# A change to a kernel

A Trainium2 kernel in raw Bass. Each change is traced through the code before it is run; then its result is given, and at the end why.

## The inputs

From the reference program:

~~~python
D_MODEL = 1024
BATCH = 1
SEQ = 256
DEPTH = 1
CTX_LEN = 256
GRID_W = 64
D_MIX = 1024
HEAD_DIM = 64
N_Q_HEADS = 8
N_KV_HEADS = 2
Q_PER_KV = N_Q_HEADS // N_KV_HEADS
D_ATTN = N_Q_HEADS * HEAD_DIM
D_KV = N_KV_HEADS * HEAD_DIM
N_GM_GROUPS = 8
GM_GROUP_DIM = 64
D_GM = N_GM_GROUPS * GM_GROUP_DIM
CHUNK = 128
Q_BLOCK = 128
D_IN = D_ATTN + 2 * D_KV + 2 * D_GM
ROPE_THETA = 10000.0
N_EXPERTS = 16
CAPACITY_FACTOR = 2
EXPERT_FF = 2048
EPS = 1e-6
FF_HALF = 2816
F_GROUPS = 4
F_GROUP_DIM = 128
F_WIDTH = F_GROUPS * F_GROUP_DIM
M_HEADS = 4
M_HEAD_DIM = 256
M_WIDTH = M_HEADS * M_HEAD_DIM
CONV_K = 3
N_ADA = 9
COL_F = 0
COL_Q = COL_F + F_WIDTH
COL_K = COL_Q + M_WIDTH
COL_V = COL_K + M_WIDTH
COL_O = COL_V + M_WIDTH
COL_GATES = COL_O + M_WIDTH
COL_BR = COL_GATES + 4 * M_HEADS
IN_WIDTH = COL_BR + 2 * D_MODEL
DEPTH_3 = 2
N_META = 16
N_MIXERS = 2
RMS_EPS = 1e-6
MLA_HEADS = 8
QK_NOPE = 128
QK_ROPE = 64
V_HEAD = 128
Q_LORA = 384
KV_LORA = 256
ROPE_BASE = 10000.0
def setup_inputs(seed=0):
    out = dict(first_inputs(seed))
    for name, value in second_inputs(seed + 1).items():
        if name != "x":
            out[name + "_2"] = value
    for name, value in third_inputs(seed + 2).items():
        if name != "x":
            out[name + "_3"] = value
    return out
def setup_inputs(seed=0):
    import zlib
    import numpy as np
    out = dict(_drawn_inputs(seed))
    spreads = {}
    factors = {'q_gain': 8.0,
     'k_gain': 8.0,
     'v_gain': 3.889,
     'b_s': 4.027,
     'conv_b_2': 8.0,
     'a_norm_g_3': 8.0,
     'a_q_norm_g_3': 8.0,
     'a_kv_norm_g_3': 8.0,
     'b_norm_g_3': 41.22,
     'b_conv_b_3': 55.306,
     'b_b_rg_3': 64.0,
     'b_b_ig_3': 64.0,
     'final_norm_g_3': 169.095}
    for name, (base, spread) in spreads.items():
        noise = np.random.default_rng([zlib.crc32(name.encode()), seed]).standard_normal(out[name].shape)
        drawn = base * np.exp(spread * noise) if base else spread * noise
        out[name] = __import__('jax').numpy.asarray(drawn.astype(out[name].dtype))
    for name, factor in factors.items():
        out[name] = (out[name] * factor).astype(out[name].dtype)
    return out
~~~

## The kernel

This version passes the check below. Parts that the changes do not touch are left out, as marked.

~~~python
from contextlib import ExitStack
import numpy as np
import concourse.bass as bass
from concourse import mybir
F32 = mybir.dt.float32
F32R = mybir.dt.float32r
ALU = mybir.AluOpType
ACT = mybir.ActivationFunctionType
AX = mybir.AxisListType.X
D = 1024
NSLOT = 6
BIG = 13200
# ... lines 13 to 37 left out
def build(nc, I, out, dbg=None):
# ... lines 39 to 41 left out
def _build(nc, I, out, ctx, dbg):
    def sb(name, shape, dt=F32):
        return ctx.enter_context(nc.sbuf_tensor(name, shape, dt))
# ... lines 45 to 48 left out
    HH = sb("HH", [128, 8, 512], F32R)
    HL = sb("HL", [128, 8, 512], F32R)
    WB = sb("WB", [128, 2, 2, 2048], F32R)
    RB = sb("RB", [128, 2, 2, 512], F32R)
# ... lines 53 to 57 left out
    mcol1 = sb("mcol1", [128, 48, 2])
    mcol2 = sb("mcol2", [128, 72, 2])
    AB = sb("AB", [128, 64])
    BO = sb("BO", [128, 36])
    st = sb("st", [128, 64])
    PB = [ctx.enter_context(nc.psum_tensor(f"pb{i}", [128, 512], F32)) for i in range(8)]
# ... lines 64 to 67 left out
    def wait(e, toks):
        for t in toks:
            if t is None:
                continue
            s, n, key = t
            if waited[e].get(key, 0) < n:
                eng[e].wait_ge(s, n)
                waited[e][key] = n
# ... lines 76 to 79 left out
    def last(e):
        return (esem[e], count[e], e) if count[e] else None
    def V(name, *args, w=(), **kw):
        wait("v", [last("v"), *w])
        return done("v", name(*args, **kw))
    def A(out_, in_, func, w=(), **kw):
        wait("a", [last("a"), *w])
        return done("a", nc.scalar.activation(out_, in_, func, **kw))
    def G(name, *args, w=(), **kw):
        wait("g", [last("g"), *w])
        return done("g", name(*args, **kw))
    def mm(o, l, r, start=True, stop=True, w=(), inc=False):
        wait("t", w)
        i = nc.tensor.matmul(o, l, r, start=start, stop=stop)
        return done("t", i) if inc else None
    def tp(o, in_, w=(), inc=False):
        n = in_.shape[0]
        wait("t", w)
        i = nc.tensor.transpose(o, in_, ident[0:n, 0:n])
        return done("t", i) if inc else None
    ve = nc.vector
    tt, ts, stt, cp = ve.tensor_tensor, ve.tensor_scalar, ve.scalar_tensor_tensor, ve.tensor_copy
    nload = [0]
    stores = []
    def store(dst, src, w):
        wait("s", w)
        s = sem(f"st{len(stores)}")
        nc.sync.dma_start(dst, src).then_inc(s, 16)
        stores.append(s)
        return (s, 16, f"st{len(stores)}")
    def dump(name, ap, w):
        if dbg is not None and name in dbg:
            t = store(dbg[name], ap, w)
            wait("v", [t])
            wait("a", [t])
    def load_once(dst, src):
        nload[0] += 1
        s = sem(f"ld{nload[0]}")
        nc.sync.dma_start(dst, src).then_inc(s, 16)
# ... lines 119 to 125 left out
    def load(src, n, pat=None, parts=128, **dims):
# ... lines 127 to 130 left out
        if slot_last[i] is not None:
            wait("s", slot_last[i].free)
# ... lines 133 to 136 left out
        nc.sync.dma_start(s.ap, src).then_inc(slot_sem[i], 16)
# ... lines 138 to 142 left out
    def scratch():
# ... lines 144 to 150 left out
        if slot_last[i] is not None:
            for e in "va":
                wait(e, [*slot_last[i].free, slot_last[i].tok])
# ... lines 154 to 159 left out
    class Stream:
# ... lines 161 to 165 left out
        def ahead(self):
            if self.n == len(self.specs):
                return
            src, n, pat, dims = self.specs[self.n]
# ... lines 170 to 178 left out
            for (x, y) in ((0, m), (m, n)):
                ta = A(WB[:, b, 0, x:y], flat[:, x:y], ACT.Copy, w=[s.tok, wb_free[b]])
                tv = V(tt, WB[:, b, 1, x:y], flat[:, x:y], WB[:, b, 0, x:y].bitcast(F32), ALU.subtract,
# ... lines 182 to 202 left out
        mm(o, l[0], r[0], start, False, w=w)
        mm(o, l[0], r[1], False, False)
        return mm(o, l[1], r[0], False, stop, inc=inc)
    rbn = [0]
    rb_free = [None, None]
    def halves(x, n, w):
        b = rbn[0] % 2
        rbn[0] += 1
        ta = A(RB[:, b, 0, 0:n], x, ACT.Copy, w=[*w, rb_free[b]])
        tv = V(tt, RB[:, b, 1, 0:n], x, RB[:, b, 0, 0:n].bitcast(F32), ALU.subtract, w=[ta, *w, rb_free[b]])
        return b, (RB[:, b, 0, 0:n], RB[:, b, 1, 0:n]), [ta, tv]
    bank = [None] * 8
    def barrier():
        return [last(e) for e in "vagt"]
    def join():
        a, v, t = last("a"), last("v"), last("t")
        wait("v", [a, t])
        wait("a", [v, t])
    def barrier_all():
        b = barrier()
        for e in "vagt":
            wait(e, b)
# ... lines 225 to 233 left out
    ident = k("ident")
    ones = k("ones")
    def col(name, i=0, n=1):
        return cols[:, CO[name] + i:CO[name] + i + n]
    def arena(start=0):
        at = [start]
        def take(*shape, parts=128):
            n = 1
            for s in shape:
                n *= s
            ap = big[0:parts, at[0]:at[0] + n]
            at[0] += n
            assert at[0] <= BIG, at[0]
            if len(shape) == 2:
                ap = ap.rearrange("p (a b) -> p a b", a=shape[0])
            elif len(shape) == 3:
                ap = ap.rearrange("p (a b c) -> p a b c", a=shape[0], b=shape[1])
            return ap
        return take
    for e in "vagt":
        wait(e, [t_k, t_cols])
    wait("a", [V(ve.memset, st[:], 1.0)])
# ... lines 256 to 265 left out
    def rstd_of(base, n, d, t, eps=1e-6, src=None, dst=None, parts=128):
        s = st[0:parts, base:base + n] if src is None else src
        t = V(ts, s, s, 1.0 / d, eps, ALU.mult, ALU.add, w=[t])
        t = A(s, s, ACT.Sqrt, w=[t])
        return V(ve.reciprocal, s, s, w=[t])
    def transposed(tiles, regions, xn, w, ready, f32=None, both=True):
        c0, c1 = regions[0][0], regions[-1][1]
        late = None
# ... lines 274 to 287 stand in the diff
                if late:
                    late()
# ... lines 290 to 295 stand in the diff
        return t2
# ... lines 297 to 302 stand in the diff
            if i % 2 == 0:
                ready.append(V(ts, xn(i)[0:n, :], ap, st[0:n, r:r + 1], None, ALU.mult, w=w))
            else:
                ready.append(A(xn(i)[0:n, :], ap, ACT.Copy, scale=st[0:n, r:r + 1], w=w))
        return ready
    def modulated_T(tiles, regions, xn, w, f32=None, both=True):
        ready = scaled(tiles, xn, w)
        return transposed(tiles, regions, xn, [last("t")], ready, f32, both)
    def gemv(w_dram, which, bname, nchunk, mcol, acc):
        for nb in range((nchunk + 3) // 4):
# ... lines 313 to 323 left out
            for j in range(q):
# ... lines 325 to 328 left out
                bank[acc] = V(tt, mcol[:, c:c + 4, :], PB[acc][:, 0:8].rearrange("p (i c) -> p i c", c=2),
                              col(bname, c, 4)[:, :, None].to_broadcast([128, 4, 2]), ALU.add, w=[e])
                wait("t", [bank[acc]])
            yield
    def run(g):
        for _ in g:
            pass
# ... lines 336 to 348 stand in the diff
        V(tt, t1[1], x2, sin, ALU.mult)
        V(tt, dst1, t1[0], t1[1], ALU.subtract)
        V(tt, t1[0], x1, sin, ALU.mult)
        V(tt, t1[1], x2, cos, ALU.mult)
        return V(tt, dst2, t1[0], t1[1], ALU.add)
    only = dbg.get("only") if dbg else None
    def XT(kk, c, n=128):
        wait("t", xt_tok[kk])
        return HH[:, kk, c:c + n], HL[:, kk, c:c + n]
    def both(*gens):
        gens = list(gens)
        while gens:
            for g in list(gens):
                try:
                    next(g)
                except StopIteration:
                    gens.remove(g)
# ... lines 366 to 392 left out
    S = Stream()
# ... lines 394 to 397 left out
    s_3 = S.add(rows2(I["a_w_in_3"][0], 0, 704) + [cols256(I["a_w_in_3"][0], 704 + 256 * p) for p in range(4)]
# ... lines 399 to 402 left out
    def first():
# ... lines 404 to 406 left out
        wait("t", [t])
        take = arena()
        xn = take(4, D)
        tl = [(X[:, i, :], 128, i, 128 * i) for i in range(4)]
        t = rstd([(X[:, i, :], 128) for i in range(4)], 0, D, w=[t_x, t_c], junk=xn[:, 0, :])
        ready = scaled(tl, lambda i: xn[:, i, :], [t])
        g1 = gemv(I["w_mod"][0], 0, "b_mod", 12, mcol1, 7)
# ... lines 414 to 419 stand in the diff
        join()
        def vectors():
            yield from g1
            yield from gemv(I["w_ada_2"][0], 1, "b_ada_2", 18, mcol2, 7)
        g2 = vectors()
        take = arena()
# ... lines 426 to 428 left out
        wait("s", ready)
# ... lines 430 to 473 left out
        s1, s2 = take(256), take(256)
        pr = [[take(512), take(512)] for _ in range(2)]
        pT = [take(4, 256), take(4, 256)]
        junk = pT[0].rearrange("p a b -> p (a b)")
        for i in range(4):
            n0 = 0 if i < 2 else 512
            nh = 10 if i < 2 else 2
            src = qkv[:, i, n0:640]
            dst = nrm[:, n0:640]
# ... lines 483 to 504 left out
            else:
                e = tp(PB[3][:, 0:128], nrm[:, 512:640], w=[t, bank[3]], inc=True)
                wait("v", [e])
# ... lines 508 to 512 left out
        def scores(h):
            pl, r = h % 4, 64 * (h // 4)
            for i in range(2):
                e = mm(PB[i][:, :], qT[r:r + 64, pl, 128 * i:128 * i + 128], kT[r:r + 64, :], w=[t_q, bank[i]], inc=True)
                mx, p = st[:, 32 + i:33 + i], pr[h % 2][i]
                V(ve.tensor_reduce, mx, PB[i][:, :], AX, ALU.max, w=[e])
                t = V(ts, mx, mx, -0.125, None, ALU.mult)
                bank[i] = A(p, PB[i][:, :], ACT.Exp, bias=mx, scale=0.125, accum_out=st[:, 34 + i:35 + i], w=[t, soft[h - 2] if h > 1 else None])
                V(ve.reciprocal, st[:, 36 + i:37 + i], st[:, 34 + i:35 + i], w=[bank[i]])
                t = V(ts, p, p, st[:, 36 + i:37 + i], None, ALU.mult)
            return t
        def values(h, t):
            for i in range(2):
                for s_ in range(4):
                    e = tp(PB[2 + i][:, 128 * s_:128 * s_ + 128], pr[h % 2][i][:, 128 * s_:128 * s_ + 128], w=[t, bank[2 + i]], inc=True)
                bank[2 + i] = A(pT[h % 2][:, :, 128 * i:128 * i + 128], PB[2 + i][:, :].rearrange("p (s t) -> p s t", s=4),
                                ACT.Copy, w=[e])
            soft[h] = e
            steps(g2, 4)
            b = 4 + h % 2
            ro = 64 * (h % 2)
            for s_ in range(4):
                e = mm(PB[b][ro:ro + 64, 0:256], qkv[:, s_, 640 + 64 * (h // 4):704 + 64 * (h // 4)], pT[h % 2][:, s_, :],
                       s_ == 0, s_ == 3, w=[bank[3], bank[b]], inc=s_ == 3)
            ta = A(HH[ro:ro + 64, h // 2, 0:256], PB[b][ro:ro + 64, 0:256], ACT.Copy, w=[e, t_proj])
            bank[b] = V(tt, HL[ro:ro + 64, h // 2, 0:256], PB[b][ro:ro + 64, 0:256], HH[ro:ro + 64, h // 2, 0:256].bitcast(F32),
                        ALU.subtract, w=[ta])
# ... lines 540 to 563 left out
        for h in range(8):
            t2 = scores(h + 1) if h < 7 else None
            values(h, t)
            t = t2
            steps(gg, 1)
        run(gg)
        run(g2)
        ws.free = [last("t")]
        gains.free = [last("v")]
        t_mix = [last("v"), last("a")]
# ... lines 574 to 580 stand in the diff
                kk = 2 * q + a
                for i in range(2):
                    for j in range(2):
                        b = 2 * i + j + 4
                        e = mm3(PB[b][:, :], XT(kk, 128 * i), (w_.H[:, a, 512 * j:512 * j + 512], w_.L[:, a, 512 * j:512 * j + 512]),
                                kk == 0, kk == 7, w=[*w_.toks[a], *t_mix, bank[b]], inc=i + j == 2)
            S.done(8 + q, e)
        tmp = pr[0][0]
# ... lines 589 to 596 left out
        gT = big[:, 0:4096].rearrange("p (e t) -> p e t", e=16)
        take = arena()
        xn = take(2, D)
# ... lines 600 to 603 left out
        take = arena(4096)
# ... lines 605 to 621 left out
        mx = st[:, 8:10]
        V(ve.tensor_reduce, mx, lg, AX, ALU.max, w=[e])
        t = V(tt, aff, lg, mx[:, :, None].to_broadcast([128, 2, 16]), ALU.subtract)
        bank[4] = t
        t = A(aff, aff, ACT.Exp, w=[t])
        V(ve.tensor_reduce, mx, aff, AX, ALU.add, w=[t])
# ... lines 628 to 632 left out
        bank[4] = V(cp, rT, PB[4][0:16, 0:256], w=[e])
        cur = rT
        for r in range(4):
            V(ve.max, m8, cur)
            V(ve.match_replace, rW, m8, cur, -1.0)
            cur = rW
# ... lines 639 to 644 left out
        bank[4] = V(cp, slotT, PB[4][:, 0:32].rearrange("p (i e) -> p i e", i=2), w=[e])
# ... lines 646 to 648 left out
        wait("t", [t_pos])
        for kk in range(8):
# ... lines 651 to 655 left out
        wait("a", [e])
# ... lines 657 to 670 left out
        wait("t", [last("v"), last("a")])
        wait("v", [last("t"), last("a")])
        wait("a", [last("t"), last("v")])
# ... lines 674 to 687 left out
        for x in range(16):
# ... lines 689 to 723 left out
            if x == 4:
                t_g = row_of(tmp_row, mcol1[:, 40:48, 0], sil[1], [last("t"), last("a")])
# ... lines 726 to 741 left out
    def halves_of(x, h, l, w):
        ta = A(h, x, ACT.Copy, w=w)
        return V(tt, l, x, h.bitcast(F32), ALU.subtract, w=[ta, *w])
# ... lines 745 to 747 left out
        for i, (g, ch, which) in enumerate(((0, 1, 0), (0, 1, 1), (2, 4, 0), (2, 4, 1), (4, 7, 0))):
# ... lines 749 to 762 left out
    def post(nt, G_, banks, tmp, e, t_g):
# ... lines 764 to 767 left out
        def root(i):
            V(tt, st[:, i:i + 1], st[:, 8 + 2 * i:9 + 2 * i], st[:, 9 + 2 * i:10 + 2 * i], ALU.add, w=[r[i]])
            rstd_of(i, 1, D, None)
        squares(0)
        for i in range(nt):
            if i + 1 < nt:
                squares(i + 1)
            root(i)
            for j in range(2):
# ... lines 777 to 782 stand in the diff
        hid = take(22, T)
        xn = hid.rearrange("p a b -> p (a b)")
        tmp = [take(512), take(512)]
# ... lines 786 to 792 stand in the diff
        t = rstd_x([(X[:, i, :], 128) for i in range(nn)], xn[:, 0:D])
        reg = []
        for z, p in enumerate(pre[:nn // 2]):
            reg.append((256 * z, 256 * z + 256, (lambda q, p=p: AB2[:, 8 * p + q:8 * p + q + 1]),
                        (lambda q, z=z: mcol2[:, sh * 8 + q, z:z + 1])))
# ... lines 798 to 803 stand in the diff
                w_ = S.get(s0 + 2 * p + q)
                for f in range(2):
                    b = bs + 2 * q + f
                    for kk in range(8):
                        e = mm3(PB[b][:, 0:T], (w_.H[:, kk, 128 * f:128 * f + 128], w_.L[:, kk, 128 * f:128 * f + 128]),
                                XT(kk, 0, T), kk == 0, kk == 7, w=[*w_.toks[kk // 4], bank[b]], inc=kk == 7)
                    if q == 0:
                        bank[b] = A(sl[f][:, 0:T], PB[b][:, 0:T], ACT.Silu, w=[e, sfree[f]])
                    else:
# ... lines 813 to 821 stand in the diff
            cur = nx
            if n < 21:
                nx = halves(hid[:, n + 1, :], T, [sfree[0], sfree[1]])
            b_, (h_, l_), tk = cur
            a = n % 2
            for i in range(nt):
                for j in range(2):
                    b = 2 * i + j
                    e = mm3(PB[b][:, :], (h_[:, 128 * i:128 * i + 128], l_[:, 128 * i:128 * i + 128]),
                            (w_.H[:, a, 512 * j:512 * j + 512], w_.L[:, a, 512 * j:512 * j + 512]), n == 0, n == 21,
                            w=[*w_.toks[a], *tk, bank[b]], inc=i == nt - 1 and j == 1)
            rb_free[b_] = e
            if a == 1:
# ... lines 835 to 841 stand in the diff
                A(cs[:, i, :, 0], col(l, 0, 8), ACT.Silu)
                A(cs[:, i, :, 1], col(c, 0, 8), ACT.Silu)
            wait("t", [last("a")])
            run(gemv(I["w_ada_2"][0], 1, "b_ada_2", 18, mcol2, 7))
            wait("s", [t_c])
            t_c2 = load_once(X[:, 2:4, :], I["ctx_2"].rearrange("a (t p) d -> p (a t) d", p=128))
            wait("v", [t_c2, t_x])
            wait("a", [t_c2, t_x])
# ... lines 850 to 856 left out
        dump("ffb", X[:, 0:2, :], [last("v")])
    def mixer():
        xn = big[:, 0:4096].rearrange("p (a b) -> p a b", a=4)
        m0, o0 = at["merge"], at["out"]
        t = rstd_x([(X[:, i, :], 128) for i in range(4)], xn[:, 0, :])
        modulated_T([(X[:, i, :], 128, 16 + i, 128 * i) for i in range(4)],
                    [(0, 256, lambda q: AB2[:, 16 + q:17 + q], lambda q: mcol2[:, 24 + q, 0:1]),
                     (256, 512, lambda q: AB2[:, 24 + q:25 + q], lambda q: mcol2[:, 24 + q, 1:2])],
# ... lines 865 to 877 stand in the diff
        so = take(2, 256)
        hs = take(2, 256)
        C = [take(2, 257) for _ in range(2)]
        inter = [take(257) for _ in range(2)]
# ... lines 882 to 893 left out
        w_ = S.get(s_mix)
        for kk in range(8):
# ... lines 896 to 906 left out
        def gates():
# ... lines 908 to 948 left out
            for d in range(2):
# ... lines 950 to 953 left out
                t2 = A(small[s_, 8:12], small[s_, 8:12], ACT.Exp)
# ... lines 955 to 973 left out
        def fourier():
            zf = sc3.ap[:, 0:1024].rearrange("p (a b) -> p a b", a=2)
            m12 = sc3.ap[:, 1024:2048].rearrange("p (a b) -> p a b", a=2)
            for q in range(2):
                w_ = S.get(s_mix + 1 + q)
                for a in range(4):
                    for i in range(2):
                        e = mm3(PB[6 + i][:, :], XT(4 * q + a, 128 * i), (w_.H[:, a, :], w_.L[:, a, :]),
                                q + a == 0, 4 * q + a == 7, w=[*w_.toks[a // 2], bank[6 + i]], inc=True)
                S.done(s_mix + 1 + q, e)
                yield
            fr = load(I["four"], 1280)
            f1 = fr.ap[:, 0:1024].rearrange("p (i n) -> p i n", i=2)
            cc, ns = fr.ap[:, 1024:1152], fr.ap[:, 1152:1280]
            for i in range(2):
                t = V(tt, zf[:, i, :], PB[6 + i][:, :], hg.ap[:, 1024:1536], ALU.add, w=[e, hg.tok])
                bank[6 + i] = t
            for g in range(4):
                b = 6 + g % 2
                for i in range(2):
                    e = mm(PB[b][:, :], zf[:, i, 128 * g:128 * g + 128], f1[:, i, :], i == 0, i == 1, w=[t, fr.tok, bank[b]], inc=i == 1)
                ta = A(m12[:, g % 2, :], PB[b][:, :], ACT.Copy, w=[e, last("t")])
# ... lines 996 to 1002 stand in the diff
        tri = k("tri").rearrange("p (d t) -> p d t", d=2)
        ready = {}
        npad = [0]
        def conv(dst, src, e, ci, T):
            cw = lambda j: col("conv_w_2", 16 * j + ci)
            bname, bi = ("b_q", ci) if ci < 8 else ("b_k", ci - 8)
            P_ = pads[1][:, 0:T // 256, :] if npad[0] % 2 == 0 else pads[0][:, 0:T // 256, :]
# ... lines 1010 to 1017 left out
        def proj(h):
            z = h % 2
            if h < 4:
                for c0, dst, T, cb in ((CQ, qT[z], 256, 0), (CK, kT[z], 512, 8)):
                    w_ = S.get(at[(c0, h)])
                    for f in range(2):
                        for kk in range(8):
                            e = mm3(PB[f][:, 0:T], (w_.H[:, kk, 128 * f:128 * f + 128], w_.L[:, kk, 128 * f:128 * f + 128]),
                                    XT(kk, 0, T), kk == 0, kk == 7, w=[*w_.toks[kk // 4], bank[f]], inc=kk == 7)
                            if kk % 4 == 3 and kk < 7:
                                yield
                        bank[f] = conv(dst[:, f, :], PB[f], e, cb + 2 * h + f, T)
                        yield
                    S.done(at[(c0, h)], e)
                w_ = S.get(at[(CV, h)])
                for i in range(4):
                    b = i % 2
                    for kk in range(8):
                        e = mm3(PB[b][:, 0:256], XT(kk, 128 * i), (w_.H[:, kk, :], w_.L[:, kk, :]), kk == 0, kk == 7,
                                w=[*w_.toks[kk // 4], bank[b]], inc=kk == 7)
                    bank[b] = V(tt, va[z][:, i, 0:256], PB[b][:, 0:256], bo.ap[:, 256 * h:256 * h + 256], ALU.add, w=[e, bo.tok])
                    yield
                S.done(at[(CV, h)], e)
            if h:
                w_ = S.get(at[(CO_, h - 1)])
                for i in range(2):
                    for kk in range(8):
                        e = mm3(PB[i][:, 0:256], XT(kk, 128 * i), (w_.H[:, kk, :], w_.L[:, kk, :]), kk == 0, kk == 7,
                                w=[*w_.toks[kk // 4], bank[i]], inc=kk == 7)
# ... lines 1047 to 1052 stand in the diff
                ready[h] = [A(kT[z].rearrange("p a b -> p (a b)"), kT[z].rearrange("p a b -> p (a b)"), ACT.Silu), t]
        def finish(h):
            for i in range(2):
                t = A(inter[i][:, 0:256], hs[:, i, :], ACT.Square, accum_out=st[:, 52 + i:53 + i], w=[last("v")])
            rstd_of(52, 2, 256, t)
            A(so[:, 0, :], so[:, 0, :], ACT.Sigmoid, w=[last("v")])
            t_so = A(so[:, 1, :], so[:, 1, :], ACT.Sigmoid)
            for i in range(2):
                V(stt, hs[:, i, :], hs[:, i, :], st[:, 52 + i:53 + i], hg.ap[:, 256 * h:256 * h + 256], ALU.mult, ALU.mult, w=[hg.tok])
                t = V(tt, hs[:, i, :], hs[:, i, :], so[:, i, :], ALU.mult, w=[t_so])
# ... lines 1063 to 1070 stand in the diff
                yield from finish(h - 1)
            tq = ready[h]
            q_, k_, v_ = qT[z], kT[z], va[z]
            for n in range(4):
                bl = [order[d][n] for d in range(2)]
                tc_ = [slice(128 * b, 128 * b + 128) for b in bl]
# ... lines 1077 to 1116 left out
                if n >= 2:
                    for d in range(2):
                        x, I_ = 4 * d + h, inter[d]
                        bank[M_[d]] = V(ts, I_, PB[M_[d]][:, 0:257], gc[:, 2, bl[d], x:x + 1], None, ALU.mult, w=[es[d]])
                        bank[S_[d]] = V(tt, I_, I_, PB[S_[d]][:, 0:257], ALU.add)
                        dn = st[:, 50 + d:51 + d]
                        V(stt, dn, I_[:, 256:257], -1.0, I_[:, 256:257], ALU.mult, ALU.max)
                        V(ts, dn, dn, gc[:, 3, bl[d], x:x + 1], None, ALU.max)
                        V(ve.reciprocal, dn, dn)
                        if n == 2:
                            V(ts, hs[:, bl[d], :], I_[:, 0:256], dn, None, ALU.mult, w=[last("t")])
# ... lines 1128 to 1143 stand in the diff
        s1, s2 = [take(256) for _ in range(2)], [take(256) for _ in range(2)]
        for p in range(4):
            for q in range(2):
                w_ = S.get(m0 + 4 * p + q)
                for f in range(2):
                    b = 4 * f + q
                    for kk in range(8):
                        e = mm3(PB[b][:, 0:256], (w_.H[:, kk, 128 * f:128 * f + 128], w_.L[:, kk, 128 * f:128 * f + 128]),
# ... lines 1152 to 1175 stand in the diff
            w_ = S.get(o0 + kk // 2)
            cur, a = nx, kk % 2
            if kk < 7:
                nx = halves(yT[:, kk + 1, :], 256, [t_y])
            for i in range(2):
                for j in range(2):
                    b = 4 + 2 * i + j
                    e = mm3(PB[b][:, :], (cur[1][0][:, 128 * i:128 * i + 128], cur[1][1][:, 128 * i:128 * i + 128]),
# ... lines 1184 to 1190 left out
        V(ts, w_, z, 2.0, None, ALU.add, w=wt)
# ... lines 1192 to 1202 left out
    TL = [(0, 128, 16), (1, 128, 144), (2, 16, 0)]
    T3 = 272
    def third():
        wait("s", [last("v"), last("a"), last("t"), t_c])
        t_m = load_once(X[0:16, 2, :], I["meta_tokens_3"])
        for e in "va":
            wait(e, [t_m, t_x])
        def norm_T(gname, xnb):
            t = rstd_x([(X[0:n, i, :], n) for i, n, c in TL], xnb)
# ... lines 1212 to 1225 stand in the diff
                        e = mm3(PB[b][:, :], (cur[1][0][:, c:c + 128], cur[1][1][:, c:c + 128]),
                                (w_.H[:, a, 512 * j:512 * j + 512], w_.L[:, a, 512 * j:512 * j + 512]), kk == 0, kk == 7,
                                w=[*w_.toks[a], *cur[2], bank[b]], inc=True)
                rb_free[cur[0]] = e
                if a:
                    S.done(s0 + kk // 2, e)
            for i, n, c in tls:
                for j in range(2):
                    b = 2 * i + j
                    x_tok[i] = bank[b] = V(tt, X[0:n, i, 512 * j:512 * j + 512], X[0:n, i, 512 * j:512 * j + 512], PB[b][0:n, :],
                                           ALU.add, w=[e])
        x_tok[2] = None
        norm_T("a_norm", big[:, 0:3 * D])
        take = arena()
# ... lines 1240 to 1246 left out
        vt = take(3, D)
        yT = take(8, T3)
# ... lines 1249 to 1251 left out
        wait("s", barrier())
# ... lines 1253 to 1279 left out
        def latents():
# ... lines 1281 to 1295 left out
            for q in range(5):
# ... lines 1297 to 1299 left out
                dst, g = (qlT[:, q, :], col("a_qn", q)) if q < 3 else (kvT[:, q - 3, :], col("a_kvn", q - 3))
# ... lines 1301 to 1334 left out
        for i, n, c in TL:
            for j in range(2):
# ... lines 1337 to 1341 left out
                bank[b] = A(vt[0:n, i, 512 * j:512 * j + 512], PB[b][0:n, :], ACT.Copy, w=[e])
        wait("v", [last("t"), last("a"), t_mask])
        wait("a", [last("t"), last("v")])
        qf, pf = qr.rearrange("p a b -> p (a b)"), pj.rearrange("p a b -> p (a b)")
        prob = [qf[:, 0:816].rearrange("p (i t) -> p i t", i=3), pf[:, 0:816].rearrange("p (i t) -> p i t", i=3)]
        pT = pf[:, 816:1632].rearrange("p (i t) -> p i t", i=3)
        qn = [qf[:, 816:1088], scr.rearrange("p a b -> p (a b)")[:, 0:T3]]
# ... lines 1349 to 1361 stand in the diff
                b = 2 + i
                mm(PB[b][0:n, 0:T3], qn[z][:, c:c + n], kn[z], True, False, w=[bank[0], bank[1], bank[b]])
                es.append(mm(PB[b][0:n, 0:T3], qrT[r:r + 64, h // 2, c:c + n], krT[r:r + 64, :], False, True, inc=True))
            for (i, n, c), e in zip(TL, es):
                b, p = 2 + i, prob[z][0:n, i, :]
                bank[b] = V(stt, p, PB[b][0:n, 0:T3], SC, mask[0:n, i, :], ALU.mult, ALU.add, w=[e, t_B[h - 2] if h > 1 else None])
# ... lines 1368 to 1401 stand in the diff
        project(yT, s_3 + 8, TL)
        dump("mla", X[:, 0:2, :], [last("v")])
        norm_T("b_norm", big[:, 0:3 * D])
        take = arena()
        uT = take(8, T3)
        gT = take(8, T3)
        pad = [take(T3 + 3) for _ in range(2)]
        al = take(8, T3)
        ml = take(8, T3)
        bl = take(8, T3)
        sp = take(8)
# ... lines 1413 to 1423 left out
        for p in range(4):
            for q in range(2):
                w_ = S.get(s_3 + 12 + 2 * p + q)
                for f in range(2):
                    o = 2 * p + f
                    b = 4 * (p % 2) + 2 * q + f
                    for kk in range(8):
                        e = mm3(PB[b][:, 0:T3], (w_.H[:, kk, 128 * f:128 * f + 128], w_.L[:, kk, 128 * f:128 * f + 128]),
                                XT(kk, 0, T3), kk == 0, kk == 7, w=[*w_.toks[kk // 4], bank[b]], inc=kk == 7)
                    if q == 0:
                        P_ = pad[f]
                        bank[b] = V(cp, P_[:, 3:3 + T3], PB[b][:, 0:T3], w=[e])
                        V(ts, uT[:, o, :], P_[:, 0:T3], col("conv_w_3", o), col("conv_b_3", o), ALU.mult, ALU.add)
                        for j in range(1, 4):
                            V(stt, uT[:, o, :], P_[:, j:j + T3], col("conv_w_3", 8 * j + o), uT[:, o, :], ALU.mult, ALU.add)
                    else:
# ... lines 1440 to 1445 stand in the diff
            for f in range(2):
                o = 2 * g + f
                for q in range(2):
                    b = 4 * (g % 2) + 2 * f + q
                    for kk in range(2):
                        e = mm3(PB[b][:, 0:T3], (ws[q].H[:, g, kk, 128 * f:128 * f + 128], ws[q].L[:, g, kk, 128 * f:128 * f + 128]),
                                hv[kk][1], kk == 0, kk == 1, w=[*ws[q].toks[0], *ws[q].toks[1], *hv[kk][2], bank[b]], inc=kk == 1)
# ... lines 1453 to 1479 stand in the diff
            t = V(stt, X[:, i, :], X[:, i, :], st[:, 16 + i:17 + i], fg.ap, ALU.mult, ALU.mult, w=[fg.tok])
        fg.free = [t]
        store(out.rearrange("a (t p) d -> p (a t) d", p=128), X[:, 0:2, :], [t])
    for nm, fn in (("first", first), ("second", second), ("third", third)):
        if only is None or nm in only:
# ... lines 1485 to 1524 left out
def layout(I):
# ... lines 1526 to 1542 left out
    rows = {"q_gain": np.tile(np.asarray(I["q_gain"])[0], 8), "k_gain": np.tile(np.asarray(I["k_gain"])[0], 2),
# ... lines 1544 to 1553 left out
def kernel(**inputs):
# ... lines 1555 to 1557 left out
    arrays, I = {}, {}
    for name, a in arrays_of(inputs).items():
        arrays[f"in_{name}"] = a
        I[name] = nc.dram_tensor(f"in_{name}", a.shape, mybir.dt.from_np(a.dtype), kind="ExternalInput").ap()
# ... lines 1562 to 1565 left out
~~~

## The check

Each version is built for the chip and then run in the instruction-level simulator with its race detector on. The run must end, and the outputs must be finite and agree with the reference within bounds. A version can fail by a data race, a semaphore race, a deadlock, NaN or inf, wrong values, a read of memory that it has not written, or a refusal by the build. The simulator fills memory that was never written with NaN and refuses most reads of bytes that still belong to an earlier tile.

## Change 1, to the kernel above

~~~diff
--- before.py
+++ after.py
@@ -274,14 +274,20 @@
         for kk in range(8):
             b = kk % 4
             for i, (ap, n, r, c) in enumerate(tiles):
-                t = tp(PB[b][:, c:c + n], xn(i)[0:n, kk * 128:kk * 128 + 128], w=[ready[i], bank[b]], inc=True)
+                q = b if c < regions[0][1] else 4 + b
+                te = tp(PB[q][:, c:c + n], xn(i)[0:n, kk * 128:kk * 128 + 128], w=[ready[i], bank[q]], inc=True)
+                if q == b:
+                    t = te
             v = tmpT[:, kk % 2, :] if f32 is None else f32[:, kk, :]
-            for (x, y, a, s) in regions:
-                if s is None:
-                    t2 = V(ts, v[:, x:y], PB[b][:, x:y], a(kk), None, ALU.mult, w=[t, ta_T[kk % 2]])
-                else:
-                    t2 = V(ts, v[:, x:y], PB[b][:, x:y], a(kk), s(kk), ALU.mult, ALU.add, w=[t, ta_T[kk % 2]])
+            x, y, a, s = regions[0]
+            if s is None:
+                t2 = V(ts, v[:, x:y], PB[b][:, x:y], a(kk), None, ALU.mult, w=[t, ta_T[kk % 2]])
+            else:
+                t2 = V(ts, v[:, x:y], PB[b][:, x:y], a(kk), s(kk), ALU.mult, ALU.add, w=[t, ta_T[kk % 2]])
             bank[b] = t2
+            if len(regions) == 2:
+                x, y, a, s = regions[1]
+                bank[4 + b] = A(v[:, x:y], PB[4 + b][:, x:y], ACT.Identity, bias=s(kk), scale=a(kk), w=[te, *tv_T[kk % 2]])
             if both:
                 ta = A(HH[:, kk, c0:c1], v[:, c0:c1], ACT.Copy, w=[t2, *w])
                 ta_T[kk % 2] = ta
@@ -290,6 +296,7 @@
                 def late(kk=kk, v=v, ta=ta):
                     tv = V(tt, HL[:, kk, c0:c1], v[:, c0:c1], HH[:, kk, c0:c1].bitcast(F32), ALU.subtract, w=[ta, *w])
                     xt_tok[kk] = [*xt_tok[kk], ta, tv]
+                    tv_T[kk % 2] = [tv]
                     return tv
         if both:
             t2 = late()
@@ -297,6 +304,7 @@
     tmpT = sb("tmpT", [128, 2, 512])
     xt_tok = [[]] * 8
     ta_T = [None, None]
+    tv_T = [[], []]
     def scaled(tiles, xn, w):
         ready = []
         for i, (ap, n, r, c) in enumerate(tiles):
@@ -336,13 +344,15 @@
     def steps(g, n):
         for _ in range(n):
             next(g, None)
+    def row_steps(dst, c8, tmp, w, bank_=3):
+        for z in range(2):
+            t = V(tt, tmp.rearrange("p (k f) -> p k f", k=4), ident[:, None, :].to_broadcast([128, 4, 128]),
+                  c8[:, 4 * z:4 * z + 4, None].to_broadcast([128, 4, 128]), ALU.mult, w=[*w, last("t")])
+            yield
+            e = mm(PB[bank_][:, :], ones, tmp, w=[t, bank[bank_]], inc=True)
+            bank[bank_] = A(dst[:, 512 * z:512 * z + 512], PB[bank_][:, :], ACT.Copy, w=[e])
     def row_of(dst, c8, tmp, w, bank_=3):
-        for kk in range(8):
-            d = tmp[:, (kk % 2) * 128:(kk % 2) * 128 + 128]
-            t = V(ts, d, ident, c8[:, kk:kk + 1], None, ALU.mult, w=[*w, last("t")])
-            e = mm(PB[bank_][:, (kk % 4) * 128:(kk % 4) * 128 + 128], ones, d, w=[t, bank[bank_]], inc=True)
-            if kk % 4 == 3:
-                bank[bank_] = A(dst[:, (kk - 3) * 128:(kk + 1) * 128], PB[bank_][:, :], ACT.Copy, w=[e])
+        run(row_steps(dst, c8, tmp, w, bank_))
         return bank[bank_]
     def rope(dst1, dst2, x1, x2, cos, sin, t1, w):
         V(tt, t1[0], x1, cos, ALU.mult, w=w)
@@ -414,6 +424,7 @@
         steps(g1, 9)
         for i, which in enumerate((0, 1)):
             V(stt, AB[:, 8 * i:8 * i + 8], mcol1[:, 8:16, which], 1.0, col("g_mix", 0, 8), ALU.add, ALU.mult)
+        wait("a", [last("v")])
         t_h = transposed(tl, [(0, 256, lambda q: AB[:, q:q + 1], lambda q: mcol1[:, q, 0:1]),
                               (256, 512, lambda q: AB[:, 8 + q:9 + q], lambda q: mcol1[:, q, 1:2])],
                          lambda i: xn[:, i, :], [], ready)
@@ -574,7 +585,7 @@
         V(stt, AB[:, 16:24], mcol1[:, 32:40, 0], 1.0, col("g_ffn", 0, 8), ALU.add, ALU.mult)
         sc = scratch()
         gt = sc.ap[:, 0:1024]
-        t_g = row_of(gt, mcol1[:, 16:24, 0], s1, [])
+        t_g = row_of(gt, mcol1[:, 16:24, 0], pr[0][0], [])
         for q in range(4):
             w_ = S.get(8 + q)
             for a in range(2):
@@ -777,6 +788,9 @@
                 b = banks[2 * i + j]
                 V(stt, tmp[0], PB[b][:, :], st[:, i:i + 1], G_[i // 2][:, 512 * j:512 * j + 512], ALU.mult, ALU.mult, w=[t_g])
                 x_tok[i] = bank[b] = V(tt, X[:, i, 512 * j:512 * j + 512], X[:, i, 512 * j:512 * j + 512], tmp[0], ALU.add)
+    def row_all(dsts, c8s, tmp):
+        for d, c8 in zip(dsts, c8s):
+            yield from row_steps(d, c8, tmp, [], 3)
     def half_ffn(nt, done_ctx, pre, sh, gates, s0):
         take = arena()
         T = 128 * nt
@@ -786,7 +800,6 @@
         sl = [take(T), tmp[1]]
         sc = scratch()
         Gr = [sc.ap[:, D * z:D * z + D] for z in range(len(gates))]
-        t_g = None
         nn = 2 if done_ctx else nt
         for e in "v":
             wait(e, [last("a")])
@@ -798,6 +811,7 @@
         modulated_T([(X[:, i, :], 128, 16 + i, 128 * i) for i in range(nn)], reg, lambda i: xn[:, D * i:D * i + D], [t])
         join()
         sfree = [last("v")] * 2
+        rows = row_all(Gr, gates, tmp[0])
         for p in range(11):
             bs = 4 * (p % 2)
             for q in range(2):
@@ -813,9 +827,8 @@
                         sfree[f] = bank[b] = V(tt, hid[:, 2 * p + f, :], sl[f][:, 0:T], PB[b][:, 0:T], ALU.mult,
                                                w=[e, bank[bs + f]])
                 S.done(s0 + 2 * p + q, e)
-            if p == 0:
-                for z, c8 in enumerate(gates):
-                    t_g = row_of(Gr[z], c8, tmp[0] if T == 256 else RBf, [], bank_=7)
+            steps(rows, 1)
+        t_g = last("a")
         nx = halves(hid[:, 0, :], T, [sfree[0], sfree[1]])
         for n in range(22):
             w_ = S.get(s0 + 22 + n // 2)
@@ -835,7 +848,6 @@
                 S.done(s0 + 22 + n // 2, e)
         post(nt, Gr, list(range(8)), tmp, e, t_g)
         sc.free = [last("v")]
-    RBf = sb("RBf", [128, 256])
     def second():
         if only and "first" not in only:
             for i, (l, c) in enumerate((("c", "c_ctx"), ("c_2", "c_ctx_2"))):
@@ -865,13 +877,13 @@
                     lambda i: xn[:, i, :], [t])
         join()
         take = arena()
-        yfT = take(4, 256)
-        hmT = take(8, 256)
+        yH, yL = (RB[:, z].rearrange("p a b -> p (a b)").rearrange("p (g t) -> p g t", g=4) for z in range(2))
+        t_yf = [None]
+        hmT = take(6, 256)
         gr = 512
         MM = take(gr, parts=36)
         dec = take(8, 4)
         gc = take(4, 4, 8)
-        kept = 3072 + 512 + 32 + 128
         qT = [take(2, 256) for _ in range(2)]
         kT = [take(2, 512) for _ in range(2)]
         va = [take(4, 257) for _ in range(2)]
@@ -996,7 +1008,7 @@
                 yield
                 mm(PB[b][:, 0:256], cc, m12[:, g % 2, 0:256], True, False, w=[ta])
                 e = mm(PB[b][:, 0:256], ns, m12[:, g % 2, 256:512], False, True, inc=True)
-                bank[b] = V(cp, yfT[:, g, :], PB[b][:, 0:256], w=[e])
+                t_yf[0] = bank[b] = halves_of(PB[b][:, 0:256], yH[:, g, :], yL[:, g, :], [e, *rb_free])
                 yield
             fr.free = [e]
             sc3.free = [e, last("v"), last("a")]
@@ -1047,6 +1059,8 @@
                     bank[i] = V(tt, so[:, i, :], PB[i][:, 0:256], bo.ap[:, 768 + 256 * h:1024 + 256 * h], ALU.add, w=[e])
                     yield
                 S.done(at[(CO_, h - 1)], e)
+            if h == 4:
+                halves_of(hmT[:, :, :], HH[:, 0:6, 256:512], HL[:, 0:6, 256:512], [last("v"), last("t")])
             if h < 4:
                 t = last("v")
                 A(qT[z].rearrange("p a b -> p (a b)"), qT[z].rearrange("p a b -> p (a b)"), ACT.Silu, w=[t])
@@ -1063,8 +1077,12 @@
                 yield
                 for f in range(2):
                     e = tp(PB[6 + i][:, 128 * f:128 * f + 128], hs[:, i, 128 * f:128 * f + 128], w=[t, bank[6 + i]], inc=f == 1)
-                bank[6 + i] = V(cp, hmT[:, 2 * h:2 * h + 2, 128 * i:128 * i + 128],
-                                PB[6 + i][:, 0:256].rearrange("p (f t) -> p f t", f=2), w=[e])
+                src = PB[6 + i][:, 0:256].rearrange("p (f t) -> p f t", f=2)
+                c = 128 * i
+                if h < 3:
+                    bank[6 + i] = V(cp, hmT[:, 2 * h:2 * h + 2, c:c + 128], src, w=[e])
+                else:
+                    bank[6 + i] = halves_of(src, HH[:, 6:8, 256 + c:384 + c], HL[:, 6:8, 256 + c:384 + c], [e])
         def mlstm(h):
             z = h % 2
             if h:
@@ -1128,16 +1146,16 @@
                         else:
                             V(stt, hs[:, bl[d], :], I_[:, 0:256], dn, hs[:, bl[d], :], ALU.mult, ALU.add)
         t_C = [None, None]
-        both(gates(), fourier())
-        run(proj(0))
-        dump("yfT", yfT, [last("v")])
+        def others():
+            yield from fourier()
+            yield from proj(0)
+        both(gates(), others())
         for h in range(4):
             both(mlstm(h), proj(h + 1))
         run(finish(3))
         bo.free = hg.free = [last("v")]
-        dump("hmT", hmT, [last("v")])
         barrier_all()
-        take = arena(kept)
+        take = arena()
         yT = take(8, 256)
         tmp = [take(512), take(512)]
         Gr = take(D)
@@ -1152,24 +1170,21 @@
                                 XT(kk, 0, 256), kk == 0, kk == 7, w=[*w_.toks[kk // 4], bank[b]], inc=kk == 7)
                     bank[b] = A((s1, s2)[q][f], PB[b][:, 0:256], ACT.Sigmoid, bias=col(("b_gf", "b_gm")[q], 2 * p + f), w=[e, last("v")])
                 S.done(m0 + 4 * p + q, e)
-            for q, (src, nk) in ((2, (yfT, 4)), (3, (hmT, 8))):
+            for q, nk in ((2, 4), (3, 8)):
                 w_ = S.get(m0 + 4 * p + q)
-                nx = halves(src[:, 0, :], 256, [])
                 for kk in range(nk):
-                    cur = nx
-                    if kk < nk - 1:
-                        nx = halves(src[:, kk + 1, :], 256, [])
+                    src = (yH[:, kk, :], yL[:, kk, :]) if q == 2 else (HH[:, kk, 256:512], HL[:, kk, 256:512])
                     for f in range(2):
                         b = 4 * f + q
                         e = mm3(PB[b][:, 0:256], (w_.H[:, kk, 128 * f:128 * f + 128], w_.L[:, kk, 128 * f:128 * f + 128]),
-                                cur[1], kk == 0, kk == nk - 1, w=[*w_.toks[kk // (nk // 2)], *cur[2], bank[b]], inc=f == 1)
-                    rb_free[cur[0]] = e
+                                src, kk == 0, kk == nk - 1, w=[*w_.toks[kk // (nk // 2)], bank[b]], inc=True)
                 S.done(m0 + 4 * p + q, e)
                 for f in range(2):
                     s_ = (s1, s2)[q - 2][f]
                     bank[4 * f + q] = V(tt, s_, s_, PB[4 * f + q][:, 0:256], ALU.mult, w=[e, last("a")])
             for f in range(2):
                 t_y = V(tt, yT[:, 2 * p + f, :], s1[f], s2[f], ALU.add)
+        rb_free[0] = rb_free[1] = e
         tg = row_of(Gr, AB2[:, 56:64], tmp[0], [])
         nx = halves(yT[:, 0, :], 256, [t_y])
         for kk in range(8):
@@ -1212,14 +1227,14 @@
             modulated_T([(X[0:n, i, :], n, 16 + i, c) for i, n, c in TL],
                         [(0, T3, lambda q: col(gname, q), None)], lambda i: xnb[:, D * i:D * i + D], [t])
             join()
-        def project(yT, s0, tls):
+        def project(yT, s0, tls, prepare=lambda kk: None):
             w = [last("v"), last("a")]
-            nx = halves(yT[:, 0, :], T3, w)
+            nx = halves(yT[:, 0, :], T3, [*w, prepare(0)])
             for kk in range(8):
                 w_ = S.get(s0 + kk // 2)
                 cur, a = nx, kk % 2
                 if kk < 7:
-                    nx = halves(yT[:, kk + 1, :], T3, w)
+                    nx = halves(yT[:, kk + 1, :], T3, [*w, prepare(kk + 1)])
                 for i, n, c in tls:
                     for j in range(2):
                         b = 2 * i + j
@@ -1349,13 +1364,15 @@
         kn = [qf[:, 1088:1360], kn1]
         SC = float(192) ** -0.5
         t_B = [None] * 8
-        def scores(h):
+        def keys(h):
             z = h % 2
             for (dst, src, nk, b) in ((qn[z], qlT, 3, 0), (kn[z], kvT, 2, 1)):
                 for q in range(nk):
                     wa = uq[q].ap[:, 192 * h:192 * h + 128] if b == 0 else uk[q].ap[:, 256 * h:256 * h + 128]
                     e = mm(PB[b][:, 0:T3], wa, src[:, q, :], q == 0, q == nk - 1, w=[bank[b]], inc=q == nk - 1)
                 bank[b] = A(dst, PB[b][:, 0:T3], ACT.Copy, w=[e])
+        def scores(h):
+            z = h % 2
             r = 64 * (h % 2)
             es = []
             for i, n, c in TL:
@@ -1368,34 +1385,40 @@
                 mx = st[0:n, 40 + i:41 + i]
                 V(ve.tensor_reduce, mx, p, AX, ALU.max)
                 t = V(ts, mx, mx, -1.0, None, ALU.mult)
-                A(p, p, ACT.Exp, bias=mx, accum_out=st[0:n, 44 + i:45 + i], w=[t])
-            ta = last("a")
+                ta = A(p, p, ACT.Exp, bias=mx, accum_out=st[0:n, 44 + i:45 + i], w=[t])
             for i, n, c in TL:
                 p = prob[z][0:n, i, :]
                 V(ve.reciprocal, st[0:n, 44 + i:45 + i], st[0:n, 44 + i:45 + i], w=[ta])
                 t = V(ts, p, p, st[0:n, 44 + i:45 + i], None, ALU.mult)
             return t
-        def values(h, t):
+        PL = {0: (5, 0), 1: (5, 256), 2: (6, 0)}
+        def turned(h, t):
             z = h % 2
-            tk = []
             for ki, kn_, kc in TL:
-                b = 5 + ki
+                b, o = PL[ki]
                 for i, n, c in TL:
                     if c >= kc:
-                        e = tp(PB[b][0:kn_, c:c + n], prob[z][0:n, i, kc:kc + kn_], w=[t, bank[b]], inc=True)
-                bank[b] = A(pT[0:kn_, ki, kc:T3], PB[b][0:kn_, kc:T3], ACT.Copy, w=[e])
+                        e = tp(PB[b][0:kn_, o + c - kc:o + c - kc + n], prob[z][0:n, i, kc:kc + kn_], w=[t, bank[b]], inc=True)
+            for ki, kn_, kc in TL:
+                b, o = PL[ki]
+                bank[b] = ta = A(pT[0:kn_, ki, kc:T3], PB[b][0:kn_, o:o + T3 - kc], ACT.Copy, w=[e])
             t_B[h] = e
-            t = last("a")
-            b = 0
+            return ta
+        def values(h, t):
             for y, (ki, kn_, kc) in enumerate((TL[2], TL[0], TL[1])):
-                e = mm(PB[b][:, kc:T3], vt[0:kn_, ki, 128 * h:128 * h + 128], pT[0:kn_, ki, kc:T3], y == 0, y == 2,
-                       w=[t, bank[b]], inc=y == 2)
-            bank[b] = V(tt, yT[:, h, :], PB[b][:, 0:T3], yT[:, h, :], ALU.mult, w=[e])
+                e = mm(PB[7][:, kc:T3], vt[0:kn_, ki, 128 * h:128 * h + 128], pT[0:kn_, ki, kc:T3], y == 0, y == 2,
+                       w=[t, bank[7]], inc=y == 2)
+            bank[7] = V(tt, yT[:, h, :], PB[7][:, 0:T3], yT[:, h, :], ALU.mult, w=[e])
+            wait("a", [e])
+        keys(0)
         t = scores(0)
         for h in range(8):
-            t2 = scores(h + 1) if h < 7 else None
-            values(h, t)
-            t = t2
+            if h < 7:
+                keys(h + 1)
+            ta = turned(h, t)
+            if h < 7:
+                t = scores(h + 1)
+            values(h, ta)
         for s in uq + uk:
             s.free = [last("t")]
         dump("yT3", yT, [last("v")])
@@ -1440,6 +1463,7 @@
                         bank[b] = A(gT[:, o, :], PB[b][:, 0:T3], ACT.Silu, w=[e])
                 S.done(s_3 + 12 + 2 * p + q, e)
         t_u = last("v")
+        tq = [None] * 4
         ws = [S.get(s_3 + 20, False), S.get(s_3 + 21, False)]
         for g in range(4):
             hv = [halves(uT[:, 2 * g + kk, :], T3, [t_u]) for kk in range(2)]
@@ -1453,27 +1477,29 @@
                     bank[b] = A((al, bl)[q][:, o, :], PB[b][:, 0:T3], ACT.Sigmoid, bias=col(("b_rg", "b_ig")[q], o), w=[e])
             for kk in range(2):
                 rb_free[hv[kk][0]] = e
+            t = last("a")
+            g2_ = slice(2 * g, 2 * g + 2)
+            for o in (2 * g, 2 * g + 1):
+                t = V(ts, al[:, o, :], al[:, o, :], sp[:, o:o + 1], None, ALU.mult, w=[t])
+            A(ml[:, g2_, :], al[:, g2_, :], ACT.Tanh, w=[t])
+            V(tt, bl[:, g2_, :], bl[:, g2_, :], uT[:, g2_, :], ALU.mult)
         for q in range(2):
             S.done(s_3 + 20 + q, e)
         S.ahead()
-        for o in range(8):
-            t = V(ts, al[:, o, :], al[:, o, :], sp[:, o:o + 1], None, ALU.mult, w=[last("a")] if o == 0 else [])
-        V(tt, bl[:, :, :], bl[:, :, :], uT[:, :, :], ALU.mult)
-        for o in range(0, 8, 4):
-            A(ml[:, o:o + 4, :], al[:, o:o + 4, :], ACT.Tanh, w=[t])
-            t1 = A(al[:, o:o + 4, :], al[:, o:o + 4, :], ACT.Exp)
-            V(tt, uT[:, o:o + 4, :], al[:, o:o + 4, :], al[:, o:o + 4, :], ALU.mult, w=[t1])
-            t2 = V(stt, uT[:, o:o + 4, :], uT[:, o:o + 4, :], 1.0, ml[:, o:o + 4, :], ALU.add, ALU.mult)
-        for o in range(0, 8, 4):
-            A(ml[:, o:o + 4, :], uT[:, o:o + 4, :], ACT.Sqrt, scale=-1.0, w=[t2])
-        t = last("a")
-        V(ve.memset, ml[:, :, 0:1], 1.0, w=[t])
-        V(tt, bl[:, :, :], bl[:, :, :], ml[:, :, :], ALU.mult)
-        for o in range(8):
+        for o in range(0, 8, 2):
+            t = A(al[:, o:o + 2, :], al[:, o:o + 2, :], ACT.Exp, w=[last("v")])
+            V(tt, uT[:, o:o + 2, :], al[:, o:o + 2, :], al[:, o:o + 2, :], ALU.mult, w=[t])
+            t = V(stt, uT[:, o:o + 2, :], uT[:, o:o + 2, :], 1.0, ml[:, o:o + 2, :], ALU.add, ALU.mult)
+            tq[o // 2] = t
+        for o in range(0, 8, 2):
+            tq[o // 2] = A(ml[:, o:o + 2, :], uT[:, o:o + 2, :], ACT.Sqrt, scale=-1.0, w=[tq[o // 2]])
+        def recur(o):
+            if o % 2 == 0:
+                V(ve.memset, ml[:, o:o + 2, 0:1], 1.0, w=[tq[o // 2]])
+                V(tt, bl[:, o:o + 2, :], bl[:, o:o + 2, :], ml[:, o:o + 2, :], ALU.mult)
             V(ve.tensor_tensor_scan, ml[:, o, :], al[:, o, :], bl[:, o, :], 0.0, ALU.mult, ALU.add)
-            V(tt, gT[:, o, :], gT[:, o, :], ml[:, o, :], ALU.mult)
-        dump("gT3", gT, [last("v")])
-        project(gT, s_3 + 22, TL[0:2])
+            return V(tt, gT[:, o, :], gT[:, o, :], ml[:, o, :], ALU.mult)
+        project(gT, s_3 + 22, TL[0:2], recur)
         fg = load(I["rows"][:, RO["final_g"]:RO["final_g"] + 1024], 1024)
         t = rstd_x([(X[:, i, :], 128) for i in range(2)], uT.rearrange("p a b -> p (a b)"))
         for i in range(2):
~~~

### Trace

1. Hunks in order.
   - `transposed`: region 1 moves to banks 4..7, evacuated on ScalarE, with new `tv_T`.
   - `row_steps`: 512-wide `tmp`, two matmuls.
   - `first`: one wait added; the row temp becomes `pr[0][0]`.
   - `half_ffn`: `rows` stepped per `p` in bank 3; `RBf` removed.
   - `mixer`: `yH`/`yL` placed in `RB`, `hmT` cut to 6 chunks, `HH`/`HL` columns 256:512 reused, `proj(0)` beside `gates`, arena restarted at 0.
   - `project`: gains `prepare`.
   - MLA: `keys`/`scores`/`turned`/`values` over banks 0..7.
   - Recurrence: scaling moved into the group loop, scans into `recur`.

2. Does `transposed` lose an order on `tmpT`? At kk=0 columns 0 and 128 go to PB[0], 256 and 384 to PB[4]. VectorE waits `t`, the last tile of PB[0]; ScalarE waits `te`. At kk=2 ScalarE overwrites `tmpT[0]` upper half after `tv_T[0]`, set by `late` of kk=0, which is issued during kk=1. The `HH` copy is a later ScalarE op that waits `last("a")`; `tv` waits `ta`, so it sees the ScalarE half. At kk=7 PB[7] waits `bank[7]`, last written under kk=3. With one region (0,272), columns 16, 144 and 0 all stay below 272 and `t` is the last transpose. Closed.

3. Who orders ScalarE's new reads of `AB`, `AB2`, `mcol1`, `mcol2`? In `first`, `wait("a", [last("v")])` follows the `AB` writes. In the other two-region call, in `mixer`, `scaled` gives tile 1 to ScalarE with `w=[t]`, a VectorE token later than those vectors. Scale and bias are `[128,1]` pointers, which ACTIVATE takes. Bank 7 is also the `gemv` accumulator, but `bank[acc]` covers it. The inner yields of `gemv` are left out.

4. `row_steps`: z=0 fills `tmp[128,512]` with four diagonal blocks, and `ones` times it gives 512 fp32 columns, exactly one bank. z=1 rewrites `tmp` after `last("t")`, which includes the z=0 matmul because `inc=True`. Widths: `pr[0][0]`, `tmp[0]` in `half_ffn` and `tmp[0]` in `mixer` are all `take(512)`. `sil[1]` in the expert loop is declared in lines left out, so its width cannot be checked.

5. `rows` in `half_ffn`: p=0 emits the VectorE product; p=1 the matmul into PB[3], the copy, and the next product. Even p uses banks 0..3, odd p 4..7. The p=1 matmul waits `bank[3]`, p=0's product token; p=2's group waits the ScalarE copy. Two gates take five resumptions of the eleven available. Nothing else writes `tmp[0]` in this loop (`sl[1]` is `tmp[1]`). `t_g = last("a")` lies after all row copies. Closed.

6. `yH = RB[:,0]` and `yL = RB[:,1]` cover both `halves` buffers. The fourier writes wait `*rb_free`, so old PE readers are finished. No printed `halves` call lies between fourier and merge. After the merge `rb_free[0] = rb_free[1] = e`, the last merge matmul, before `halves(yT[:, 0, :])`. PE reads follow `barrier_all()`. Each tensor holds 4x256=1024 elements, equal to 2x512. PSUM is read by ScalarE and then by VectorE waiting `ta`, so no bank collision arises.

7. Is `hmT` complete when `h == 4` converts it? In `both(mlstm(3), proj(4))`, `mlstm` goes first each round. `finish(2)` yields twice, so its third resumption does the second copy. `proj(4)` yields at i=0 and i=1 and reaches `halves_of` only on its third resumption, after that copy was issued. `last("v")` covers it. The margin is exact and it holds.

8. Are `HH` columns 256:512 still needed then? K and V projections use 512 columns, the last in `proj(3)`, ended before this `both`. `last("t")` covers their inc'ed matmuls, and the Trainium skill's tensor-engine page says matmuls complete in program order. The O projections and the merge's `XT(kk, 0, 256)` projections read columns 0:256. `finish(3)` writes `HH[:, 6:8, 256+c:384+c]`, disjoint chunks, after `e`. `barrier_all` precedes the reads.

9. `take = arena()` reuses old `yfT`, `hmT` and state space; all are consumed and `barrier_all()` stands before the first new write.

10. `both(gates(), others())`: `proj(0)` opens groups in PB[0] and PB[1] and yields at kk=3. A group of `gates` in those banks would break them. The banks of `gates` are left out; the printed lines show no conflict, and `fourier` keeps 6 and 7. A residual risk stays.

11. MLA loop, h=0: `keys(1)` fills `qn[1]`, `kn[1]`; `turned(0)`; `scores(1)`; `values(0)`. `scores(1)` waits `bank[0], bank[1]`, the copies of `keys(1)`. `keys(2)` rewrites `qn[0]` after its own matmul, later on PE than the reads of `scores(0)`. `scores(2)` rewrites `prob[0]` with `t_B[0]`, set in `turned(0)`.

12. `turned` layout: ki=0 uses PB[5] 0:256, ki=1 PB[5] 256:384, ki=2 PB[6] 0:272, and the copies read exactly those widths. Copies wait the last transpose `e`, and the next head's transposes wait `bank[5]`, the later copy. `pT` is rewritten after transposes that follow `values(h-1)` on PE. `values` opens PB[7] with key tile 2 over 0:272, then adds 16:272 and 144:272. Correct.

13. Recurrence: `t = last("a")` before scaling `al` covers both sigmoids and ScalarE's reads of `uT`. The tanh waits the scaled `al`; exp waits `last("v")`; the sqrt into `ml` waits the product that read the tanh. `recur(0)` waits the sqrt, sets column 0 of chunks 0 and 1, multiplies `bl`, and scans chunk 0; `recur(1)` finds chunk 1 scaled. Its token enters `halves` before `gT` is read. The default `prepare` returns None, which `wait` skips.

14. Every wait names an already issued instruction, so no cycle forms, and memory use shrinks. The riskiest visible access is the `HH` upper-half overwrite, closed by `last("t")` and the round order in step 7. What remains are unseen lines: `sil[1]` width, `gates` banks and `gemv` yields. The forecast is a pass.

Verdict before the run: it passes the check (chance of passing: 81 in 100).

### Result

The version passed the check.

## Why change 1 passed

A near version failed with a data race:

~~~text
RaceCondition: Single-core race (core 0)
READ(AB) without proper synchronization with prior op WRITE(AB) which is DVE instruction #11, but this READ is only synchronized with DVE instructions through #9.
Prior Instruction I-194 : DVE TensorScalarPtr wait:S[s_v]>=10 out=[dt.float32@AB_set+8:[[64, 128], [1, 8]]] in=[dt.float32@mcol1_set+17:[[96, 128], [2, 8]], 1, dt.float32@cols_set+64:[[407, 128], [1, 8]]] op0=AluOpType.add reverse0=False op1=AluOpType.mult reverse1=False apply_transpose=False is_tensor_scalar_addr=False is_scalar_tensor_tensor=True is_tensor_tensor_scan=False negate_second_output=False  update:S[s_v]++1
[cut]
~~~

From that version to this one:

~~~diff
--- before.py
+++ after.py
@@ -425,4 +425,5 @@
         for i, which in enumerate((0, 1)):
             V(stt, AB[:, 8 * i:8 * i + 8], mcol1[:, 8:16, which], 1.0, col("g_mix", 0, 8), ALU.add, ALU.mult)
+        wait("a", [last("v")])
         t_h = transposed(tl, [(0, 256, lambda q: AB[:, q:q + 1], lambda q: mcol1[:, q, 0:1]),
                               (256, 512, lambda q: AB[:, 8 + q:9 + q], lambda q: mcol1[:, q, 1:2])],
~~~

The easiest place to break is the first ScalarE evacuation in `transposed`. The change moves region 1 to `A(v[:, x:y], ..., bias=s(kk), scale=a(kk), w=[te, *tv_T[kk % 2]])`, so ScalarE now reads `AB`, which VectorE used to read on its own queue.

In `first`, `scaled(tl, ...)` issues before `g1` and before the `AB` products, so its ScalarE waits are too old. At kk=0 `tv_T[0]` is `[]`, and `te` is a PE token whose transposes wait only `ready[i]` and `bank[q]`. The `HH` copy waits `t2` but comes after the read. Only `wait("a", [last("v")])`, placed after both `AB` products, orders it.

The near version lacks exactly that line. Its message names the write at `AB_set+8`, 8 columns wide, by DVE instruction #11 (`wait:S[s_v]>=10`). That is the i=1 product, `AB[:, 8:16]`. The read was synchronised only through #9. The message prints no reader, which is likely the kk=0 Identity with scale `AB[:, 8 + q:9 + q]`.

The rule, that a cross-engine read must be synchronised with the producer's engine through the producing instruction, comes from the message. The Trainium skill's architecture page agrees: engines run in parallel and synchronise only through semaphores.

On a chip. No chip run of this version is shown, and a pass in the simulator leaves that open.

The trace in hindsight. The forecast was right. Step 3 decided it: it asked who orders ScalarE's new reads and named `wait("a", [last("v")])`. It did not say why kk=0 is exposed (`tv_T` empty, `scaled` issued earlier), and step 14 ranked the `HH` overwrite as riskiest instead.



The recount agrees on two yields each in `finish(2)` and `proj(4)`, five resumptions for two gates, and 256, 128 and 272 columns in PB[5], PB[5] and PB[6].

Step 3's claim for the other two-region caller rests on left-out lines (`rstd_x`, the `AB2` writes). So do the open points on `sil[1]`, the banks of `gates` and the yields of `gemv`. The pass settles those for the simulator only.

To carry over. When an evacuation moves from VectorE to ScalarE, check that its per-partition scale and bias operands are covered by a ScalarE wait reaching their VectorE producers before the first trip, where the loop's reuse tokens are still empty.
